# A change to a kernel

A Trainium2 kernel in raw Bass for eight cores. Each change is traced through the code before it is run; then its result is given, and at the end why.

## The inputs

From the reference program:

~~~python
D_MODEL = 1024
BATCH = 1
SEQ = 2048
DEPTH = 1
CHUNK = 64
N_META = 16
MIX_WIDTH = D_MODEL
ATTN_WIDTH = MIX_WIDTH // 2
POOL_WIDTH = MIX_WIDTH - ATTN_WIDTH
HEAD_DIM = 64
N_HEADS = ATTN_WIDTH // HEAD_DIM
POOL_WINDOWS = (2, 4, 8, 16)
N_POOL_GROUPS = len(POOL_WINDOWS)
POOL_GROUP_DIM = POOL_WIDTH // N_POOL_GROUPS
IN_WIDTH = 3 * ATTN_WIDTH + N_HEADS + POOL_WIDTH
D_FF = 128 * int(round(8 * D_MODEL / 3 / 128))
CONV_WIDTH = 3
Q_BLOCK = 128
EPS = 1e-6
NEG_BIG = -1e30
kernel_name = "hybrid_fox_pool_convffn_block"
_drawn_inputs = setup_inputs
def setup_inputs(seed: int = 0) -> dict:
    key = jax.random.key(seed)
    ks = jax.random.split(key, 16)
    f32 = jnp.float32
    n = lambda k, shape, s: (jax.random.normal(k, shape, f32) * s)
    return {
        "x": n(ks[0], (BATCH, SEQ, D_MODEL), 1.0),
        "meta_tokens": n(ks[1], (N_META, D_MODEL), 1.0),
        "norm1_g": 1.0 + n(ks[2], (DEPTH, D_MODEL), 0.02),
        "w_in": n(ks[3], (DEPTH, D_MODEL, IN_WIDTH), D_MODEL ** -0.5),
        "b_f": 3.0 + n(ks[4], (DEPTH, N_HEADS), 0.5),
        "w_pool": n(ks[5], (DEPTH, N_POOL_GROUPS, POOL_GROUP_DIM, POOL_GROUP_DIM), POOL_GROUP_DIM ** -0.5),
        "pool_scale": 1.0 + n(ks[6], (DEPTH, POOL_WIDTH), 0.1),
        "w_out": n(ks[7], (DEPTH, MIX_WIDTH, D_MODEL), MIX_WIDTH ** -0.5),
        "norm2_g": 1.0 + n(ks[8], (DEPTH, D_MODEL), 0.02),
        "w_up": n(ks[9], (DEPTH, D_MODEL, 2 * D_FF), D_MODEL ** -0.5),
        "conv_w": n(ks[10], (DEPTH, CONV_WIDTH, 2 * D_FF), CONV_WIDTH ** -0.5),
        "conv_b": n(ks[11], (DEPTH, 2 * D_FF), 0.01),
        "w_down": n(ks[12], (DEPTH, D_FF, D_MODEL), D_FF ** -0.5),
        "normf_g": 1.0 + n(ks[13], (D_MODEL,), 0.02),
    }
def setup_inputs(seed=0):
    import zlib
    import numpy as np
    out = dict(_drawn_inputs(seed))
    spreads = {}
    factors = {'meta_tokens': 2.872, 'norm1_g': 4.256, 'norm2_g': 4.548, 'conv_b': 8.0, 'normf_g': 2.741}
    for name, (base, spread) in spreads.items():
        noise = np.random.default_rng([zlib.crc32(name.encode()), seed]).standard_normal(out[name].shape)
        drawn = base * np.exp(spread * noise) if base else spread * noise
        out[name] = __import__('jax').numpy.asarray(drawn.astype(out[name].dtype))
    for name, factor in factors.items():
        out[name] = (out[name] * factor).astype(out[name].dtype)
    return out
~~~

## The kernel

This version passes the check below. Parts that the changes do not touch are left out, as marked.

~~~python
from contextlib import ExitStack
import concourse.bass as bass
from concourse import mybir
ALU = mybir.AluOpType
ACT = mybir.ActivationFunctionType
AX_X = mybir.AxisListType.X
F32 = mybir.dt.float32
F32R = mybir.dt.float32r
CORES = 8
P = 128
D = 1024
KT = D // P
SEQ = 2048
META = 16
L = META + SEQ
TILES = L // P + 1
HEADS = 8
HD = 64
PAIRS = HEADS // 2
AW = HEADS * HD
GROUPS = 4
WINDOWS = (2, 4, 8, 16)
FF = 2688
FT = FF // P
# ... lines 25 to 27 left out
OWN = SEQ // CORES
HALO = 2
QN = OWN + HALO
REACH = 16
UN = QN + REACH
BLOCKS = (TILES - 1) // 2
KC = 416
KEY_BLOCKS = [(c, min(KC, L - c)) for c in range(0, L, KC)]
VH = AW // 2 + HEADS // 2
# ... lines 37 to 39 left out
for _name, _n in (("g1", KT), ("g2", KT), ("gf", KT), ("p_scale", GROUPS), ("inv_halo", GROUPS),
                  ("bias", TILES), ("valid", TILES), ("b_f", HEADS), ("conv", 2 * FT * 4)):
# ... lines 42 to 44 left out
STREAM = [("q", m) for m in range(4)]
STREAM += [("u", g) for g in range(GROUPS)] + [("v", i) for i in range(4)] + [("k", m) for m in range(4)]
STREAM += [("pool", 0)] + [("out", m) for m in range(KT)]
MLP = []
for _j in range(FT):
    MLP += [("gate", _j), ("value", _j)] + ([("down", _j - 2)] if _j >= 2 else [])
MLP += [("down", _j) for _j in range(FT - 2, FT)]
STREAM += MLP
AT = {item: i for i, item in enumerate(STREAM)}
STAGED = AT["pool", 0]
EARLY_RAW, FIRST_RAW, LATE_RAW, LATE = 2, 6, 4, AT["out", 3]
ALL_RAW = EARLY_RAW + FIRST_RAW
OUT_EARLY = {3: (AT["pool", 0], AT["out", 0]), 5: (AT["out", 1], AT["out", 2])}
WIDTH = {"v": KT // 2 * VH, "pool": GROUPS * P}
def width(i):
    return WIDTH.get(STREAM[i][0], D)
def raw_slot(i):
    if i >= LATE:
        return ALL_RAW + (i - LATE) % LATE_RAW
# ... lines 64 to 66 left out
def before(slot, i, first=0):
# ... lines 68 to 70 left out
def lo_on_vector(i):
    return i < STAGED or i >= LATE
def lo_count(i):
    return sum(lo_on_vector(j) == lo_on_vector(i) for j in range(i + 1))
def step_splits(j):
    first = AT["gate", 0] + AHEAD if j == 0 else AT["gate", j - 1] + AHEAD + 3
    return list(range(first, min(len(STREAM), AT["gate", j] + AHEAD + 3)))
# ... lines 78 to 88 left out
CHUNKS = len(KEY_BLOCKS)
# ... lines 90 to 101 left out
STORE_ORDER = [0, 1, 3, 2]
AHEAD = 6
FIRST_MAX = {(0, k): [k - 2] for k in range(2, 8)} | {(1, k): [6 + k] for k in range(4)}
FIRST_MAX |= {(1, 4): [10, 11], (1, 5): [12], (1, 6): [13], (1, 7): [14], (2, 0): [15], (2, 1): [16]}
FIRST_TURN, FIRST_SPREAD = (2, 5), (3, 1)
# ... lines 107 to 112 stand in the diff
class Pair:
    def __init__(self, hi, lo):
        self.hi, self.lo = hi, lo
    def part(self, name):
        return self.hi if name == "hi" else self.lo
def encoder_block(nc, i_, out):
    with ExitStack() as ctx:
        def sb(name, shape, dt=F32, at=ctx):
            return at.enter_context(nc.sbuf_tensor(name, shape, dt))
        def sem(name):
            return ctx.enter_context(nc.semaphore(name))
        def pair(name, shape, at=ctx):
            return Pair(sb(name + "_hi", shape, F32R, at), sb(name + "_lo", shape, F32R, at))
        small = sb("small", [P, SMALL_N])
        ident, mask = sb("ident", [P, P]), sb("mask", [P, P])
        ident_r, mask_r = sb("ident_r", [P, P], F32R), sb("mask_r", [P, P], F32R)
        ones, minus, tri = sb("ones", [P, P]), sb("minus", [P, P]), sb("tri", [P, P])
        rstd, rstd_own = sb("rstd", [P, L]), sb("rstd_own", [P, UN])
        token_diag = sb("token_diag", [P, 2 * P])
        rstd_tok = sb("rstd_tok", [P, TILES])
        fz, fe, ftot = (sb(n, [P, TILES, HEADS]) for n in ("fz", "fe", "ftot"))
        gate, gate8 = sb("gate", [P, TILES, HEADS]), sb("gate8", [P, TILES, HEADS])
        halves = sb("halves", [P, P])
        run_first = [sb(f"run_first{e}", [P, QN]) for e in range(2)]
        u32 = sb("u32", [P, GROUPS, UN])
        raw = [sb(f"raw{s}", [P, KT // 2 * VH]) for s in range(EARLY_RAW)]
        def region(size, *layouts):
            made = []
            for layout in layouts:
                with ExitStack() as once:
                    made.append(layout(once))
            sb(f"region{region_count.append(0) or len(region_count)}", [P, size // 4])
            return made
        region_count = []
        first_slots, WK, (k1_odd, slots_a), slots_b = region(
            4 * L * 4,
            lambda at: [pair(f"first{s}", [P, D], at) for s in range(4)],
# ... lines 150 to 160 stand in the diff
        (xo, xo_raw), K32, (raw_late, cat) = region(
            4 * L * 4,
            lambda at: (pair("xo", [P, KT, UN], at), sb("xo_raw", [P, KT, UN], F32, at)),
            lambda at: sb("K32", [P, PAIRS, L], F32, at),
            lambda at: ([sb(f"raw_late{s}", [P, D], F32, at) for s in range(LATE_RAW)],
                        pair("cat", [P, KT, QN], at)))
        (xo_sq, _, raw_first), V32, (h2, sq2, xg, up, cv) = region(
            TILES * HEADS * VD * 4,
            lambda at: (sb("xo_sq", [P, KT, UN], F32, at), sb("gap", [P, 5 * HEADS * VD - KT * UN], F32, at),
                        [sb(f"raw_first{s}", [P, KT // 2 * VH], F32, at) for s in range(FIRST_RAW)]),
            lambda at: sb("V32", [P, TILES, HEADS, VD], F32, at),
            lambda at: (sb("h2", [P, KT, QN], F32, at), sb("sq2", [P, 4, QN], F32, at), pair("xg", [P, KT, QN], at),
# ... lines 173 to 186 stand in the diff
        (x_raw, x_sq), (Q1, Q2), (x_own, hid) = region(
            2 * KT * (META + 2 * P) * 4,
            lambda at: (sb("x_raw", [P, KT, META + 2 * P], F32, at), sb("x_sq", [P, KT, META + 2 * P], F32, at)),
            lambda at: (sb("Q1", [P, HEADS, QN], F32R, at), sb("Q2", [P, HEADS, QN], F32R, at)),
            lambda at: (sb("x_own", [P, KT, QN], F32, at), [pair(f"hid{s}", [P, OWN], at) for s in range(2)]))
        top = fe[:, 0, 0:4]
        q32, (shift_hi, diag) = region(
            PAIRS * QN * 4,
            lambda at: sb("q32", [P, PAIRS, QN], F32, at),
            lambda at: (sb("shift_hi", [P, QN], F32R, at), sb("diag", [P, QN], F32, at)))
        bank = [ctx.enter_context(nc.psum_tensor(f"bank{b}", [P, 512], F32)) for b in range(8)]
# ... lines 198 to 211 left out
        proj_done, proj_out, v_done, v_out = sem("proj_done"), sem("proj_out"), sem("v_done"), sem("v_out")
# ... lines 213 to 215 left out
        khi_done, klo_done = [sem(f"khi_done{s}") for s in range(2)], sem("klo_done")
# ... lines 217 to 222 left out
        sums_set, recip_done, sums_spread, norm_done = (sem(n) for n in (
            "sums_set", "recip_done", "sums_spread", "norm_done"))
        pool_step, d_done, dhi_done, dlo_done = sem("pool_step"), sem("d_done"), sem("dhi_done"), sem("dlo_done")
# ... lines 226 to 229 left out
        up_done, up_out, tap_set, tap_done = sem("up_done"), sem("up_out"), sem("tap_set"), sem("tap_done")
        conv_done = [sem(f"conv_done{w}") for w in range(2)]
        silu_done, prod_done, hid_hi, hid_lo = (sem(n) for n in ("silu_done", "prod_done", "hid_hi", "hid_lo"))
        dn_done, y_done, y_added, sqf_done, sqf_added, statf_done = (sem(n) for n in (
            "dn_done", "y_done", "y_added", "sqf_done", "sqf_added", "statf_done"))
        meanf, rootf, rstdf, y_gained, y_normed, y_normed_last = (sem(n) for n in (
            "meanf", "rootf", "rstdf", "y_gained", "y_normed", "y_normed_last"))
        y_stored = [sem(f"y_stored{m}") for m in range(KT // 2)]
        block = ctx.enter_context(nc.Block())
        Q_UNIT, U_UNIT, KEY_UNIT = 0, PAIRS, PAIRS + GROUPS
        PROJ_UNITS = KEY_UNIT + len(KEY_BLOCKS) * PAIRS
        ALL_V, ALL_S = len(V_UNITS), HEADS * NS
        def const(name, n=None):
            c = small[:, SMALL[name]]
            return c if n is None else c[:, n:n + 1]
        def taps(j, w):
            c0 = SMALL["conv"].start + 4 * (2 * j + w)
# ... lines 247 to 249 left out
        def weights(i):
# ... lines 251 to 253 left out
            if kind == "v":
                return WV, n * (KT // 2 * VH)
            return slots[pair_slot(i)], 0
        def normed(part):
            if part == 0:
                return xo, xo_raw, xo_sq, slice(0, UN), rstd_own[:, :]
            c0, n = block_cols(part - 1)
            r0 = META if part > 1 and part % 2 else 0
            return xT[(part - 1) % 2], x_raw, x_sq, slice(r0, r0 + n), rstd[:, c0:c0 + n]
        def tile_cols(t):
            b = 0 if t == 0 else (t - 1) // 2
            c0 = normed(b + 1)[3].start + frames(t)[0] - block_cols(b)[0]
            return xT[b % 2], slice(c0, c0 + P)
        def key_used(x):
            b, k = KEY_ITEMS[x]
            return (xk_used, b * (KT - 1) + k + 1) if k < KT - 1 else (proj_done, KEY_UNIT + (b + 1) * PAIRS)
# ... lines 270 to 272 left out
        def used(i):
            kind, n = STREAM[i]
            return {"q": (proj_done, Q_UNIT + n + 1), "u": (proj_done, U_UNIT + n + 1), "pool": (map_done, GROUPS),
                    "out": (out_done, n + 1), "gate": (up_done, 2 * n + 1), "value": (up_done, 2 * n + 2),
                    "down": (dn_done, n + 1)}[kind]
        def head_rows(h):
            return (slice(0, HD), 64, 96) if h % 2 == 0 else (slice(HD, P), 0, 32)
# ... lines 280 to 283 left out
        def chunk_cols(c):
            return slice(KEY_BLOCKS[c][0], sum(KEY_BLOCKS[c]))
        def lows(h):
            return CHUNKS + h
        def units_before(b):
            return sum(2 * len(block_tiles(x)) for x in range(b))
        @block.sync
        def _(sp):
            def load_weights(i):
                kind, n = STREAM[i]
                last = before(raw_slot, i)
                if STAGED <= i < STAGED + EARLY_RAW:
                    sp.wait_ge(xklo_done, len(KEY_ITEMS))
                elif last is not None:
                    sp.wait_ge(*lo_sem(last))
                elif i >= LATE:
                    sp.wait_ge(klo_done, lows(HEADS - 1))
                s = raw_slot(i)
                sp.dma_start(raw[s][:, 0:width(i)], i_["w_" + kind][n]).then_inc(raw_landed[s], 16)
# ... lines 303 to 313 left out
            def load_key_item(x):
# ... lines 315 to 319 left out
                sp.dma_start(key_raw(x), i_["xk"][x][:, 0:n]).then_inc(xk_landed[x % KEY_RAW], 16)
            def copy_keys(h):
                sp.wait_ge(khi_done[h % 2], CHUNKS * (h // 2 + 1))
                if h == 1:
                    sp.wait_ge(proj_done, PROJ_UNITS)
                sp.dma_start(K1[h % 2][other_half(h), :].bitcast(F32), K2[h % 2][head_rows(h)[0], :].bitcast(F32)) \
# ... lines 326 to 328 left out
            load_weights(AT["q", 0])
            load_own(1)
            for i in range(AT["q", 1], AT["u", 2]):
                load_weights(i)
            load_x(0, 0)
            load_x(0, 1)
            for i in range(AT["u", 2], AT["k", 0]):
                load_weights(i)
# ... lines 337 to 344 stand in the diff
            for i in range(STAGED, OUT_EARLY[5][0]):
                load_weights(i)
            for h in range(1, HEADS):
                copy_keys(h)
                if h == 3:
                    for i in OUT_EARLY[5]:
                        load_weights(i)
            for i in range(LATE, LATE + LATE_RAW):
                load_weights(i)
            sp.wait_ge(score_done, ALL_S)
            sp.dma_start(x_own[:, :, :], i_["x_own"]).then_inc(own_landed, 16)
            for i in range(LATE + LATE_RAW, len(STREAM)):
                load_weights(i)
# ... lines 358 to 365 left out
        @block.gpsimd
        def _(pool):
            def split_lo(i):
                w, w0 = weights(i)
                part = slice(w0, w0 + width(i))
                pool.wait_ge(w_hi, i + 1)
                nc.gpsimd.tensor_tensor(w.lo[:, part], raw[raw_slot(i)][:, 0:width(i)], w.hi[:, part].bitcast(F32),
                                        ALU.subtract).then_inc(w_lo_pool, 1)
            def after(i):
                pool.wait_ge(*lo_sem(i))
            for t, value in ((ident, 0.0), (mask, 0.0), (tri, 1.0)):
                nc.gpsimd.memset(t[:, :], value).then_inc(consts, 1)
# ... lines 378 to 390 left out
            def key_rows(s):
                nc.gpsimd.memset(K2[s][other_half(s), :].bitcast(F32), 1.0).then_inc(k_rows, 1)
                pool.wait_ge(k_rows, s + 1)
            def key_lo(h):
                rows = head_rows(h)[0]
                pool.wait_ge(khi_done[h % 2], CHUNKS * (h // 2 + 1))
# ... lines 397 to 415 stand in the diff
                steps += 1
                instruction.then_inc(pool_step, 1)
                pool.wait_ge(pool_step, steps)
            def windows(g):
                u, now, width_now, k = u32[:, g, :], u32[:, g, :], 1, 0
                while width_now < WINDOWS[g]:
                    first = 2 * width_now - 1
                    then(nc.gpsimd.tensor_tensor(wsum[k % 2][:, first:UN], now[:, first:UN],
                                                 now[:, first - width_now:UN - width_now], ALU.add))
                    now, width_now, k = wsum[k % 2], 2 * width_now, k + 1
                mean = wsum[k % 2]
                then(nc.gpsimd.tensor_scalar(mean[:, REACH + 1:UN], now[:, REACH + 1:UN], 1.0 / WINDOWS[g], None,
                                             ALU.mult))
                then(nc.gpsimd.tensor_tensor(mean[:, REACH:REACH + 1], now[:, REACH:REACH + 1], const("inv_halo", g),
                                             ALU.mult))
# ... lines 431 to 446 stand in the diff
                        split_lo(i)
                    after(OUT_EARLY[h][-1])
            for m in range(KT // 2 - 1):
                pool.wait_ge(sqf_done, m + 1)
                nc.gpsimd.tensor_tensor(sqf[:, 2 * m, :], sqf[:, 2 * m, :], sqf[:, 2 * m + 1, :], ALU.add) \
                    .then_inc(sqf_added, 1)
            pool.wait_ge(rstdf, 1)
            pool.wait_ge(y_gained, 2 * (GAIN_ORDER.index(KT // 2 - 1) + 1))
            y = h2[:, KT - 2:KT, HALO:QN]
            factors = rstd[:, 0:OWN].rearrange("p (e c) -> p e c", e=1).to_broadcast([P, 2, OWN])
            nc.gpsimd.tensor_tensor(y, y, factors, ALU.mult).then_inc(y_normed_last, 1)
        @block.scalar
        def _(act):
            def split_hi(i):
                w, w0 = weights(i)
                act.wait_ge(raw_landed[raw_slot(i)], 16 * raw_uses(i))
                kind, _ = STREAM[i]
                if kind == "k":
                    act.wait_ge(proj_done, KEY_UNIT)
                elif kind != "v":
                    last = before(pair_slot, i)
# ... lines 468 to 474 stand in the diff
                        act.wait_ge(score_done, ALL_S)
                nc.scalar.activation(w.hi[:, w0:w0 + width(i)], raw[raw_slot(i)][:, 0:width(i)], ACT.Copy) \
                    .then_inc(w_hi, 1)
            def landed(part, half):
                act.wait_ge(xo_landed[half] if part == 0 else x_landed[half], 16 * max(1, part))
            def squares(part, half):
                k0, k1 = HALVES[half]
                _, xr, xq, cols, _ = normed(part)
                n = cols.stop - cols.start
# ... lines 484 to 487 left out
            def x_hi(part, half):
                k0, k1 = HALVES[half]
                to, xr, _, cols, _ = normed(part)
                n = cols.stop - cols.start
                landed(part, half)
                if part > 2:
                    act.wait_ge(v_done, units_before(part - 2))
                for k in range(k0, k1):
                    nc.scalar.activation(to.hi[:, k, cols], xr[:, k, 0:n], ACT.Copy, scale=const("g1", k)) \
                        .then_inc(xhi_done, 1)
            def key_x_hi(x):
                k, to = KEY_ITEMS[x][1], xk[x % KEY_SLOTS]
                n = KEY_BLOCKS[KEY_ITEMS[x][0]][1]
                act.wait_ge(xk_landed[x % KEY_RAW], 16 * (x // KEY_RAW + 1))
                if x < EARLY_ITEMS:
                    act.wait_ge(v_done, units_before(BLOCKS - 1))
                elif x < KEY_SLOTS:
                    act.wait_ge(v_done, ALL_V)
# ... lines 506 to 512 left out
            def values_out(b, units):
                act.wait_ge(token_done, b + 2)
                act.wait_ge(v_ones_set, 1)
                for v in units:
                    t, e = V_UNITS[v]
                    act.wait_ge(v_done, v + 1)
# ... lines 519 to 523 left out
            def query_hi(m, copy):
                q, to = q32[:, m, :], (Q2, Q1)[copy]
                act.wait_ge(proj_out, Q_UNIT + m + 1)
                for h in (2 * m, 2 * m + 1):
                    rows = head_rows(h)[0]
                    nc.scalar.activation(to[rows, h, :], q[rows, :], ACT.Copy).then_inc(qhi_done, 1)
            def key_hi(h, c):
                rows, cols = head_rows(h)[0], chunk_cols(c)
                if h >= 2 and c == 0:
                    act.wait_ge(score_done, NS * (h - 1))
                elif h < 2:
                    act.wait_ge(proj_out, KEY_UNIT + PAIRS * c + 1)
                nc.scalar.activation(K2[h % 2][rows, cols], K32[rows, h // 2, cols], ACT.Copy) \
                    .then_inc(khi_done[h % 2], 1)
            def exps(h, n):
# ... lines 539 to 542 left out
                nc.scalar.activation(prob[s % PROBS][:, c0:QN], score_ps[s % 3][:, c0:QN], ACT.Exp, scale=SCALE,
                                     bias=gate[:, n, h:h + 1]).then_inc(exp_done, 1)
            def copy_o(h):
                rows = head_rows(h)[0]
# ... lines 547 to 550 left out
                else:
                    act.wait_ge(sums_set, 1)
                nc.scalar.activation(o_sb[rows, :], o_ps[h % 2][0:HD, 0:QN], ACT.Copy).then_inc(o_copied, 1)
                nc.scalar.activation(sums[row:row + 1, :], o_ps[h % 2][HD:VD, 0:QN], ACT.Copy).then_inc(o_copied, 1)
            def cat_split(k):
# ... lines 556 to 559 left out
                nc.scalar.activation(cat.hi[:, k, :], cat32[:, k, :], ACT.Copy).then_inc(cat_hi, 1)
# ... lines 561 to 567 left out
            split_hi(AT["q", 0])
            x_hi(0, 1)
            split_hi(AT["q", 1])
            split_hi(AT["q", 2])
            squares(0, 0)
            squares(0, 1)
            split_hi(AT["q", 3])
            split_hi(AT["u", 0])
            roots(0)
            x_hi(1, 0)
            split_hi(AT["u", 1])
            x_hi(1, 1)
            split_hi(AT["u", 2])
            squares(1, 0)
            squares(1, 1)
            split_hi(AT["u", 3])
            split_hi(AT["v", 0])
            split_hi(AT["v", 1])
            roots(1)
            split_hi(AT["v", 2])
            split_hi(AT["v", 3])
            for b in range(BLOCKS):
                units = range(units_before(b), units_before(b + 1))
                if b + 1 < BLOCKS:
# ... lines 592 to 597 left out
                    if 2 <= b < 6:
                        split_hi(AT["k", b - 2])
# ... lines 600 to 624 left out
            for c in range(CHUNKS - 2, CHUNKS):
                key_hi(0, c)
            for c in range(CHUNKS - 2, CHUNKS):
                key_hi(1, c)
            act.wait_ge(gate_done, 6)
            act.wait_ge(proj_out, PROJ_UNITS)
            for h in range(HEADS):
                for n in range(NS):
                    exps(h, n)
                    if 1 <= h < HEADS - 1 and n < CHUNKS - 1:
                        key_hi(h + 1, n + 1)
                    if h + 2 < HEADS and n == NS - 1:
                        key_hi(h + 2, 0)
# ... lines 638 to 647 stand in the diff
                        if n == 2:
                            act.wait_ge(klo_done, lows(HEADS - 1))
                        if 2 <= n < 5:
                            cat_split(n - 2)
                        if n in (6, 8, 10, 12):
                            cat_split(PAIRS + (n - 6) // 2)
            copy_o(HEADS - 1)
            split_hi(LATE)
            split_hi(LATE + 1)
            split_hi(LATE + 2)
            cat_split(PAIRS - 1)
            split_hi(LATE + 3)
            done = LATE + 4
# ... lines 661 to 664 left out
            for m in range(KT):
# ... lines 666 to 671 left out
                if m < KT - 2:
                    split_hi(done)
                    done += 1
            split_hi(done)
# ... lines 676 to 678 left out
            for i in range(done, AT["gate", 0] + AHEAD):
                split_hi(i)
            def first_tap(j, w):
# ... lines 682 to 685 left out
                nc.scalar.activation(cv[w][j % 2][:, :], up[w][:, 2:QN], ACT.Identity, scale=t[2], bias=t[3]) \
                    .then_inc(tap_set, 1)
            for j in range(FT):
                ahead = step_splits(j)
                for i in ahead[:1]:
                    split_hi(i)
                s = j % 2
                if j == FT - 1:
                    for w in range(2):
                        first_tap(j, w)
                act.wait_ge(conv_done[0], j + 1)
                nc.scalar.activation(cv[0][s][:, :], cv[0][s][:, :], ACT.Silu).then_inc(silu_done, 1)
# ... lines 698 to 709 stand in the diff
                    y = h2[:, k, HALO:QN]
                    nc.scalar.activation(y, y, ACT.Copy, scale=const("gf", k)).then_inc(y_gained, 1)
            for m in range(KT // 2):
                act.wait_ge(y_added, m + 1)
                nc.scalar.activation(sqf[:, 2 * m:2 * m + 2, :], h2[:, 2 * m:2 * m + 2, HALO:QN], ACT.Square) \
# ... lines 715 to 721 left out
        @block.vector
        def _(dve):
            def split_lo(i):
                w, w0 = weights(i)
                part = slice(w0, w0 + width(i))
                dve.wait_ge(w_hi, i + 1)
                nc.vector.tensor_tensor(w.lo[:, part], raw[raw_slot(i)][:, 0:width(i)], w.hi[:, part].bitcast(F32),
                                        ALU.subtract).then_inc(w_lo_dve, 1)
            def x_lo(part, half):
                to, xr, _, cols, _ = normed(part)
                n = cols.stop - cols.start
                for k in range(*HALVES[half]):
                    dve.wait_ge(xhi_done, KT * part + k + 1)
                    nc.vector.scalar_tensor_tensor(to.lo[:, k, cols], xr[:, k, 0:n], const("g1", k),
                                                   to.hi[:, k, cols].bitcast(F32), ALU.mult, ALU.subtract) \
                        .then_inc(xlo_done, 1)
            def key_x_lo(x):
                k, to = KEY_ITEMS[x][1], xk[x % KEY_SLOTS]
                n = KEY_BLOCKS[KEY_ITEMS[x][0]][1]
                dve.wait_ge(xkhi_done, x + 1)
                nc.vector.scalar_tensor_tensor(to.lo[:, 0:n], key_raw(x), const("g1", k), to.hi[:, 0:n].bitcast(F32),
                                               ALU.mult, ALU.subtract).then_inc(xklo_done, 1)
            def add_squares(part):
                _, _, xq, cols, _ = normed(part)
                n = cols.stop - cols.start
# ... lines 747 to 752 left out
            def factors(part):
# ... lines 754 to 756 left out
                nc.vector.tensor_scalar(factor, stat_ps[:, 0:n], 1.0 / D, EPS, ALU.mult, ALU.add).then_inc(mean_done, 1)
                dve.wait_ge(root_done, part + 1)
                nc.vector.reciprocal(factor, factor).then_inc(rstd_done, 1)
            def token_factors(b):
                dve.wait_ge(rstd_done, b + 2)
                tiles = block_tiles(b)
                for step, group in enumerate(([tiles[0:1]] if b == 0 else []) + [tiles[-2:]]):
# ... lines 764 to 766 left out
                    nc.vector.tensor_tensor(kept, rstd[:, c0:c0 + n * P].rearrange("p (t c) -> p t c", t=n),
                                            ident[:, :].rearrange("p (t c) -> p t c", t=1).to_broadcast([P, n, P]),
                                            ALU.mult).then_inc(token_step, 1)
# ... lines 770 to 772 left out
            def queries_out(m):
                dve.wait_ge(rstd_done, 1)
                dve.wait_ge(proj_done, Q_UNIT + m + 1)
                nc.vector.tensor_tensor(q32[:, m, :], own_ps[(Q_UNIT + m) % 6][:, 0:QN], rstd_own[:, REACH:UN],
                                        ALU.mult).then_inc(proj_out, 1)
            def pools_out(g):
                dve.wait_ge(proj_done, U_UNIT + g + 1)
                nc.vector.tensor_tensor(u32[:, g, :], own_ps[(U_UNIT + g) % 6][:, 0:UN], rstd_own[:, :],
                                        ALU.mult).then_inc(proj_out, 1)
            def keys_out(b, m):
                (c0, n), w = KEY_BLOCKS[b], PAIRS * b + m
                dve.wait_ge(rstd_done, BLOCKS + 1)
                dve.wait_ge(proj_done, KEY_UNIT + w + 1)
                nc.vector.tensor_tensor(K32[:, m, c0:c0 + n], key_ps[w % 6][:, 0:n], rstd[:, c0:c0 + n],
                                        ALU.mult).then_inc(proj_out, 1)
# ... lines 788 to 804 left out
            def tops(h):
# ... lines 806 to 809 left out
                nc.vector.tensor_tensor(diag[:, 0:2 * P].rearrange("p (t c) -> p t c", t=2),
                                        ident[:, :].rearrange("p (t c) -> p t c", t=1).to_broadcast([P, 2, P]),
                                        top[:, 0:2].rearrange("p (t c) -> p t c", c=1).to_broadcast([P, 2, P]),
                                        ALU.mult).then_inc(diag_done, 1)
                nc.vector.tensor_scalar(diag[:, 2 * P:QN], ident[:, P - HALO:P], top[:, 2:3], None, ALU.mult) \
                    .then_inc(diag_done, 1)
            def shifts(h):
                _, hi, lo = head_rows(h)
# ... lines 818 to 821 left out
                nc.vector.tensor_tensor(Q2[lo:lo + 1, h, :], turn_ps[lo:lo + 1, 0:QN],
                                        shift_hi[lo:lo + 1, :].bitcast(F32), ALU.subtract).then_inc(shift_done, 1)
            def reciprocals(p, x, n=1):
                dve.wait_ge(o_copied, 4 * (p + 1))
                part = slice(x * QN // RECIPS, (x + n) * QN // RECIPS)
                nc.vector.reciprocal(sums[64:P, part], sums[64:P, part]).then_inc(recip_done, n)
            def normalise(p):
                dve.wait_ge(sums_spread, p + 1)
                nc.vector.tensor_tensor(cat32[:, p, :], o_sb[:, :], turn_ps[:, 0:QN], ALU.mult).then_inc(norm_done, 1)
            def map_out(g):
                dve.wait_ge(map_done, g + 1)
                nc.vector.tensor_scalar(cat32[:, PAIRS + g, :], map_ps[g % 2][:, 0:QN], const("p_scale", g), None,
                                        ALU.mult).then_inc(map_read, 1)
            def cat_lows(x):
                k = CAT_ORDER[x]
                dve.wait_ge(cat_hi, x + 1)
                nc.vector.tensor_tensor(cat.lo[:, k, :], cat32[:, k, :], cat.hi[:, k, :].bitcast(F32),
                                        ALU.subtract).then_inc(cat_lo, 1)
# ... lines 840 to 847 left out
            split_lo(AT["q", 0])
# ... lines 849 to 861 left out
            split_lo(AT["u", 2])
            queries_out(3)
            split_lo(AT["u", 3])
            add_squares(1)
            pools_out(0)
            split_lo(AT["v", 0])
            split_lo(AT["v", 1])
# ... lines 869 to 873 left out
            split_lo(AT["v", 2])
            split_lo(AT["v", 3])
            pools_out(3)
            for b in range(BLOCKS):
# ... lines 878 to 880 left out
                if b + 1 < BLOCKS:
# ... lines 882 to 884 left out
                    if 2 <= b < 6:
                        split_lo(AT["k", b - 2])
            for x in range(EARLY_ITEMS):
                key_x_lo(x)
            dve.wait_ge(v_out, ALL_V)
            b_f = const("b_f").rearrange("p (t h) -> p t h", t=1).to_broadcast([P, TILES, HEADS])
# ... lines 891 to 895 left out
            nc.vector.tensor_tensor(fz[:, :, :], fe[:, :, :], fz[:, :, :], ALU.subtract).then_inc(f_step, 1)
            dve.wait_ge(f_step, 3)
            def by_tile(name):
                return const(name).rearrange("p (t h) -> p t h", h=1).to_broadcast([P, TILES, HEADS])
            nc.vector.tensor_tensor(fz[:, :, :], fz[:, :, :], by_tile("valid"), ALU.mult).then_inc(f_ready, 1)
            def gates():
                dve.wait_ge(f_summed, 1)
                f_sums = turn_ps[:, 0:2 * TILES * HEADS].rearrange("p (s t h) -> p s t h", s=2, h=HEADS)
                nc.vector.tensor_copy(ftot[:, :, :], f_sums[:, 1, :, :]).then_inc(f_step, 1)
                dve.wait_ge(f_step, 4)
                for h in range(HEADS):
                    nc.vector.tensor_tensor_scan(fe[:, :, h], ftot[:, :, h], ftot[:, :, h], 0.0, ALU.add, ALU.max) \
                        .then_inc(f_step, 1)
                dve.wait_ge(f_step, 4 + HEADS)
                nc.vector.tensor_tensor(gate[:, :, :], f_sums[:, 0, :, :], fe[:, :, :], ALU.add).then_inc(gate_done, 1)
                dve.wait_ge(gate_done, 1)
                nc.vector.tensor_tensor(gate[:, :, :], gate[:, :, :], ftot[:, :, :], ALU.subtract).then_inc(gate_done, 1)
                dve.wait_ge(gate_done, 2)
                nc.vector.tensor_tensor(gate[:, :, :], gate[:, :, :], by_tile("bias"), ALU.add).then_inc(gate_done, 1)
                dve.wait_ge(gate_done, 3)
                dve.wait_ge(f_act, 4)
                nc.vector.tensor_scalar(gate8[:, :, :], gate[:, :, :], 1.0 / SCALE, None, ALU.mult).then_inc(gate_done, 3)
                dve.wait_ge(gate_done, 6)
            def query_lo(m):
                dve.wait_ge(qhi_done, 4 * (m + 1))
                for h in (2 * m, 2 * m + 1):
                    rows = head_rows(h)[0]
                    nc.vector.tensor_tensor(Q1[other_half(h), h, :], q32[rows, m, :], Q2[rows, h, :].bitcast(F32),
                                            ALU.subtract).then_inc(qlo_done, 1)
# ... lines 925 to 934 left out
            for m in range(PAIRS):
# ... lines 936 to 942 left out
                keys_out(CHUNKS - 1, m)
            for h in range(HEADS):
                for n in range(NS):
                    if INV_AT.get(h // 2 - 1) == (h, n):
                        normalise(h // 2 - 1)
                    if h + 1 < HEADS:
# ... lines 949 to 954 left out
                    if h and h % 2 == 0 and n in RECIP_AT:
                        reciprocals(h // 2 - 1, RECIP_AT.index(n))
                    if h == HEADS - 1:
# ... lines 958 to 964 left out
            split_lo(LATE)
            normalise(PAIRS - 1)
            cat_lows(KT - 1)
            split_lo(LATE + 1)
            def xg_lows(m):
                dve.wait_ge(xg_hi, m + 1)
                nc.vector.scalar_tensor_tensor(xg.lo[:, m, :], h2[:, m, :], const("g2", m),
                                               xg.hi[:, m, :].bitcast(F32), ALU.mult, ALU.subtract) \
# ... lines 973 to 980 left out
            for m in range(KT):
# ... lines 982 to 989 left out
                if m < KT - 2:
                    split_lo(LATE + 2 + m)
# ... lines 992 to 994 left out
            split_lo(LATE + KT)
            dve.wait_ge(stat2_done, 1)
            nc.vector.tensor_scalar(rstd[:, 0:QN], turn_ps[:, 0:QN], 1.0 / D, EPS, ALU.mult, ALU.add).then_inc(mean2, 1)
            dve.wait_ge(root2, 1)
            nc.vector.reciprocal(rstd[:, 0:QN], rstd[:, 0:QN]).then_inc(rstd2, 1)
            dve.wait_ge(rstd2, 1)
# ... lines 1001 to 1006 stand in the diff
                if j == FT - 1:
                    dve.wait_ge(tap_set, w + 1)
                else:
                    dve.wait_ge(up_out, u + 1)
                    if w == 1 and j >= 2:
                        dve.wait_ge(hid_lo, j - 1)
                    nc.vector.tensor_scalar(to[:, :], up[w][:, 2:QN], t[2], t[3], ALU.mult, ALU.add) \
                        .then_inc(tap_done, 1)
                taps_before = 2 * u - (w if j == FT - 1 else -1)
                for tap in (1, 0):
                    if tap == 0 or j < FT - 1:
                        dve.wait_ge(tap_done, taps_before + 1 - tap)
                    nc.vector.scalar_tensor_tensor(to[:, :], up[w][:, tap:OWN + tap], t[tap], to[:, :], ALU.mult,
                                                   ALU.add).then_inc(tap_done if tap else conv_done[w], 1)
            def hidden_lo(j):
# ... lines 1022 to 1034 stand in the diff
                if j == FT - 1:
# ... lines 1036 to 1051 stand in the diff
            for m in range(KT // 2):
                dve.wait_ge(y_done, 2 * m + 2)
                y = h2[:, 2 * m:2 * m + 2, HALO:QN]
                nc.vector.tensor_tensor(y, y_ps[m][:, :].rearrange("p (e c) -> p e c", e=2), y, ALU.add) \
                    .then_inc(y_added, 1)
            dve.wait_ge(statf_done, 1)
            nc.vector.tensor_scalar(rstd[:, 0:OWN], turn_ps[:, 0:OWN], 1.0 / D, EPS, ALU.mult, ALU.add).then_inc(meanf, 1)
# ... lines 1059 to 1062 left out
            for m in range(KT // 2 - 1):
                dve.wait_ge(y_gained, 2 * (GAIN_ORDER.index(m) + 1))
                y = h2[:, 2 * m:2 * m + 2, HALO:QN]
                nc.vector.tensor_tensor(y, y, factors_f, ALU.mult).then_inc(y_normed, 1)
        @block.tensor
        def _(pe):
# ... lines 1069 to 1075 left out
            def project(u, i, c0):
                w, w0 = weights(i)
                pe.wait_ge(*lo_sem(i))
                if u >= 6:
                    pe.wait_ge(proj_out, u - 5)
                for k in range(KT):
                    if u == 0:
                        pe.wait_ge(xlo_done, k + 1)
                    mm = split_products(own_ps[u % 6][:, 0:UN - c0], w, w0, lambda b, k: xo.part(b)[:, k, c0:UN], [k],
                                        k == 0, k == KT - 1)
                mm.then_inc(proj_done, 1)
            def stats(part):
                _, _, xq, cols, _ = normed(part)
                n = cols.stop - cols.start
# ... lines 1090 to 1095 left out
            def values(b):
                pe.wait_ge(xlo_done, KT * (b + 2))
                for v in range(units_before(b), units_before(b + 1)):
# ... lines 1099 to 1104 left out
                    else:
                        pe.wait_ge(proj_out, v + 3)
                    x, cols = tile_cols(t)
                    for k in range(KT):
                        for y, (a, c) in enumerate(PASSES):
                            w0 = (e * KT + k) * VH
                            mm = nc.tensor.matmul(v_ps[v % 4][:, 0:VH], x.part(a)[:, k, cols], WV.part(c)[:, w0:w0 + VH],
                                                  start=k == 0 and y == 0, stop=k == KT - 1 and y == 2)
                    mm.then_inc(v_done, 1)
            def key_bank(w):
                if w < 2:
                    pe.wait_ge(proj_out, KEY_UNIT - 1 + w)
                elif w < 6:
                    pe.wait_ge(v_out, ALL_V - 5 + w)
                else:
                    pe.wait_ge(proj_out, KEY_UNIT + w - 5)
            def key_products(b, m, k):
                w, n, x = PAIRS * b + m, KEY_BLOCKS[b][1], xk[(KT * b + k) % KEY_SLOTS]
# ... lines 1123 to 1149 left out
            def mask_future(ps, n):
                c0 = frames(n)[0] - (L - QN)
# ... lines 1152 to 1155 left out
            def maxima(h, x):
                n, c0 = MAX_ORDER[x], first_query(MAX_ORDER[x])
                m, k0 = NS * h + x, frames(n)[0]
                if x == 0 and h == 0:
                    pe.wait_ge(proj_out, KEY_UNIT + PAIRS * (CHUNKS - 1))
# ... lines 1161 to 1163 left out
                pe.wait_ge(khi_done[h % 2], CHUNKS * (h // 2) + chunk_of(n) + 1)
# ... lines 1165 to 1169 left out
                mm = nc.tensor.matmul(ps[:, c0:QN], K2[h % 2][:, k0:k0 + P], Q2[:, h, c0:QN], start=True, stop=True)
# ... lines 1171 to 1186 left out
            def spread_sums(p):
                pe.wait_ge(recip_done, RECIPS * (p + 1))
                pe.wait_ge(shift_done, 2 * min(HEADS, 2 * p + 5))
                nc.tensor.matmul(turn_ps[:, 0:QN], halves[:, :], sums[:, :], start=True, stop=True) \
                    .then_inc(sums_spread, 1)
            def scores(h, n):
                s, c0, k0 = NS * h + n, first_query(n), frames(n)[0]
                if n == 0:
                    pe.wait_ge(shift_done, 2 * (h + 1))
                    pe.wait_ge(klo_done, lows(h))
                    pe.wait_ge(kdup_done[h % 2], 16 * (h // 2 + 1))
                    pe.wait_ge(qlo_done, HEADS)
                if s < 3:
                    pe.wait_ge(proj_out, PROJ_UNITS - 2 + s)
# ... lines 1201 to 1213 left out
            def map_pool(g):
# ... lines 1215 to 1219 left out
                w, _ = weights(i)
                split_products(map_ps[g % 2][:, 0:QN], w, 0, lambda b, k: dd.part(b)[:, k, :], [g]) \
                    .then_inc(map_done, 1)
            def mix(m, order, first, last):
# ... lines 1224 to 1229 left out
                w, _ = weights(i)
# ... lines 1231 to 1296 left out
            def up_tile(j, w, ks=range(KT)):
# ... lines 1298 to 1303 left out
                pair_w, _ = weights(i)
# ... lines 1305 to 1311 left out
            def down_tile(j):
# ... lines 1313 to 1315 left out
                w, _ = weights(i)
# ... lines 1317 to 1335 left out
                    up_tile(j, ("gate", "value").index(kind))
# ... lines 1337 to 1344 left out
def host(inputs):
# ... lines 1346 to 1374 left out
    for c in range(CORES):
        off = OWN * (CORES - 1 - c)
        xT = np.zeros((D, L), np.float32)
        xT[:, off:] = x[:L - off].T
        xT = xT.reshape(KT, P, L).transpose(1, 0, 2)
# ... lines 1380 to 1399 left out
def kernel(**inputs):
# ... lines 1401 to 1411 left out
    rows = [r.results[c]["out"].transpose(2, 1, 0).reshape(OWN, D) for c in range(CORES)]
    return np.concatenate(rows, axis=0).reshape(1, SEQ, D)
~~~

## The check

Each version is built for the chip and then run in the instruction-level simulator with its race detector on. The run must end, and the outputs must be finite and agree with the reference within bounds. A version can fail by a data race, a semaphore race, a deadlock, NaN or inf, wrong values, a read of memory that it has not written, or a refusal by the build. The simulator fills memory that was never written with NaN and refuses most reads of bytes that still belong to an earlier tile.

## Change 1, to the kernel above

~~~diff
--- before.py
+++ after.py
@@ -107,6 +107,7 @@
 HALVES = [(0, KT // 2), (KT // 2, KT)]
 KEY_ITEMS = [(b, k) for b in range(len(KEY_BLOCKS)) for k in range(KT)]
 KEY_SLOTS, KEY_RAW = 10, 4
+KEY_LOADS = [1, 2, 4, 5]
 EARLY_ITEMS = 5
 def first_query(n):
     return max(0, frames(n)[0] - (L - QN))
@@ -150,11 +151,12 @@
             lambda at: pair("WK", [P, 4 * D], at),
             lambda at: (sb("K11", [P, L], F32R, at), [pair(f"slot_a{s}", [P, D], at) for s in range(3)]),
             lambda at: [pair("slot_b", [P, D], at)])
-        WV, (k1_even, K2, slots_c), slots_d = region(
+        WV, (k1_even, K2, slots_c), (_, wsum), slots_d = region(
             2 * 2 * KT * VH * 4,
             lambda at: pair("WV", [P, 2 * KT * VH], at),
             lambda at: (sb("K10", [P, L], F32R, at), [sb(f"K2{s}", [P, L], F32R, at) for s in range(2)],
                         [pair("slot_c", [P, D], at)]),
+            lambda at: (sb("under_wsum", [P, 3 * L], F32, at), [sb(f"wsum{s}", [P, UN], F32, at) for s in range(2)]),
             lambda at: [pair(f"slot_d{s}", [P, D], at) for s in range(3)])
         K1 = [k1_even, k1_odd]
         slots = first_slots + slots_c + slots_a + slots_d + slots_b
@@ -173,14 +175,13 @@
                         [sb(f"up{w}", [P, QN], F32, at) for w in range(2)],
                         [[sb(f"cv{w}{s}", [P, OWN], F32, at) for s in range(2)] for w in range(2)]))
         raw = raw + raw_first + raw_late
-        xT, xk, (prob, o_sb, sums, cat32, dd, wsum, run_second) = region(
+        xT, xk, (prob, o_sb, sums, cat32, dd, run_second) = region(
             2 * KT * (META + 4 * P) * 4,
             lambda at: [pair("xT0", [P, KT, META + 2 * P], at), pair("xT1", [P, KT, 2 * P], at)],
             lambda at: [pair(f"xk{s}", [P, KC], at) for s in range(KEY_SLOTS)],
             lambda at: ([sb(f"prob{s}", [P, QN], F32, at) for s in range(PROBS)], sb("o_sb", [P, QN], F32, at),
                         sb("sums", [P, QN], F32, at),
                         sb("cat32", [P, KT, QN], F32, at), pair("dd", [P, GROUPS, QN], at),
-                        [sb(f"wsum{s}", [P, UN], F32, at) for s in range(2)],
                         [sb(f"run_second{e}", [P, QN], F32, at) for e in range(2)]))
         run = [run_first, run_second]
         sqf = cat32[:, :, 0:OWN]
@@ -337,8 +338,8 @@
             for b in range(1, BLOCKS):
                 load_x(b, 0)
                 load_x(b, 1)
-                if b < 5:
-                    load_weights(AT["k", b - 1])
+                if b in KEY_LOADS:
+                    load_weights(AT["k", KEY_LOADS.index(b)])
             for x in range(len(KEY_ITEMS)):
                 load_key_item(x)
             copy_keys(0)
@@ -397,19 +398,6 @@
                 nc.gpsimd.tensor_tensor(K1[h % 2][rows, :], K32[rows, h // 2, :], K2[h % 2][rows, :].bitcast(F32),
                                         ALU.subtract).then_inc(klo_done, 1)
                 pool.wait_ge(klo_done, lows(h))
-            pool.wait_ge(v_done, ALL_V)
-            for s in range(2):
-                key_rows(s)
-            rows = head_rows(0)[0]
-            for c in range(CHUNKS):
-                pool.wait_ge(khi_done[0], c + 1)
-                cols = chunk_cols(c)
-                nc.gpsimd.tensor_tensor(K1[0][rows, cols], K32[rows, 0, cols], K2[0][rows, cols].bitcast(F32),
-                                        ALU.subtract).then_inc(klo_done, 1)
-                pool.wait_ge(klo_done, c + 1)
-            pool.wait_ge(proj_out, PROJ_UNITS)
-            nc.gpsimd.memset(sums[:, :], 1.0).then_inc(sums_set, 1)
-            pool.wait_ge(sums_set, 1)
             steps = 0
             def then(instruction):
                 nonlocal steps
@@ -431,16 +419,29 @@
                 nc.gpsimd.tensor_tensor(u[:, REACH:UN], mean[:, REACH:UN], u[:, REACH:UN], ALU.subtract) \
                     .then_inc(d_done, 1)
                 pool.wait_ge(d_done, g + 1)
-            key_lo(1)
+            pool.wait_ge(v_done, ALL_V)
+            for s in range(2):
+                key_rows(s)
+            pool.wait_ge(proj_out, KEY_UNIT)
             for g in range(GROUPS):
                 windows(g)
-            key_lo(2)
+            rows = head_rows(0)[0]
+            for c in range(CHUNKS):
+                pool.wait_ge(khi_done[0], c + 1)
+                cols = chunk_cols(c)
+                nc.gpsimd.tensor_tensor(K1[0][rows, cols], K32[rows, 0, cols], K2[0][rows, cols].bitcast(F32),
+                                        ALU.subtract).then_inc(klo_done, 1)
+                pool.wait_ge(klo_done, c + 1)
+            pool.wait_ge(proj_out, PROJ_UNITS)
+            nc.gpsimd.memset(sums[:, :], 1.0).then_inc(sums_set, 1)
+            pool.wait_ge(sums_set, 1)
+            key_lo(1)
             for g in range(GROUPS):
                 pool.wait_ge(dhi_done, g + 1)
                 nc.gpsimd.tensor_tensor(dd.lo[:, g, :], u32[:, g, REACH:UN], dd.hi[:, g, :].bitcast(F32),
                                         ALU.subtract).then_inc(dlo_done, 1)
             pool.wait_ge(dlo_done, GROUPS)
-            for h in range(3, HEADS):
+            for h in range(2, HEADS):
                 key_lo(h)
                 if h in OUT_EARLY:
                     for i in OUT_EARLY[h]:
@@ -468,7 +469,7 @@
                     if last is not None:
                         act.wait_ge(*used(last))
                     elif i == STAGED:
-                        act.wait_ge(v_done, ALL_V)
+                        act.wait_ge(d_done, GROUPS)
                     elif STAGED < i < STAGED + 4:
                         act.wait_ge(proj_done, PROJ_UNITS)
                     elif i >= STAGED:
@@ -638,10 +639,10 @@
                     for done in COPY_AT:
                         if COPY_AT[done] == (h, n):
                             copy_o(done)
-                    if h + 1 in OUT_EARLY and n in (8, 10):
-                        split_hi(OUT_EARLY[h + 1][(n - 8) // 2])
-                    if h == 1 and n >= 8 and n < 8 + GROUPS:
-                        g = n - 8
+                    if h + 1 in OUT_EARLY and n in (13, 15):
+                        split_hi(OUT_EARLY[h + 1][(n - 13) // 2])
+                    if h == 0 and 3 <= n < 3 + GROUPS:
+                        g = n - 3
                         act.wait_ge(d_done, g + 1)
                         nc.scalar.activation(dd.hi[:, g, :], u32[:, g, REACH:UN], ACT.Copy).then_inc(dhi_done, 1)
                     if h == HEADS - 1:
@@ -698,12 +699,15 @@
                 if j == FT - 1:
                     act.wait_ge(rstd2, 1)
                     nc.scalar.activation(gate8[:, 0, 0:1], ones[:, 0:1], ACT.Sqrt)
-                for i in ahead[1:]:
+                late = 2 if j == 0 else len(ahead)
+                for i in ahead[1:late]:
                     split_hi(i)
                 act.wait_ge(prod_done, j + 1)
                 if j >= 2:
                     act.wait_ge(dn_done, j - 1)
                 nc.scalar.activation(hid[s].hi[:, :], cv[1][s][:, :], ACT.Copy).then_inc(hid_hi, 1)
+                for i in ahead[late:]:
+                    split_hi(i)
             def gains(m):
                 act.wait_ge(sqf_done, m + 1)
                 for k in (2 * m, 2 * m + 1):
@@ -1001,6 +1005,8 @@
             def scale_up(j, w):
                 u = 2 * j + w
                 dve.wait_ge(up_done, u + 1)
+                if j == 1:
+                    dve.wait_ge(conv_done[w], j)
                 nc.vector.tensor_tensor(up[w][:, :], up_ps[u % 3][:, 0:QN], rstd[:, 0:QN], ALU.mult).then_inc(up_out, 1)
             def convolve(j, w):
                 u, to, t = 2 * j + w, cv[w][j % 2], taps(j, w)
@@ -1022,13 +1028,28 @@
                 dve.wait_ge(hid_hi, j + 1)
                 nc.vector.tensor_tensor(hid[j % 2].lo[:, :], cv[1][j % 2][:, :], hid[j % 2].hi[:, :].bitcast(F32),
                                         ALU.subtract).then_inc(hid_lo, 1)
+            def product(j):
+                dve.wait_ge(silu_done, j + 1)
+                dve.wait_ge(conv_done[1], j + 1)
+                nc.vector.tensor_tensor(cv[1][j % 2][:, :], cv[0][j % 2][:, :], cv[1][j % 2][:, :], ALU.mult) \
+                    .then_inc(prod_done, 1)
             scale_up(0, 0)
             scale_up(0, 1)
-            for i in range(LATE + KT + 1, AT["gate", 0] + AHEAD):
+            split_lo(AT["gate", 2])
+            convolve(0, 0)
+            scale_up(1, 0)
+            split_lo(AT["value", 2])
+            convolve(0, 1)
+            scale_up(1, 1)
+            product(0)
+            for i in step_splits(0)[:1]:
                 split_lo(i)
-            for j in range(FT):
+            hidden_lo(0)
+            for i in step_splits(0)[1:]:
+                split_lo(i)
+            for j in range(1, FT):
                 ahead = step_splits(j)
-                if j:
+                if j > 1:
                     scale_up(j, 0)
                 for i in ahead[:1]:
                     split_lo(i)
@@ -1036,16 +1057,13 @@
                     hidden_lo(j - 1)
                     scale_up(j, 1)
                 convolve(j, 0)
-                if 1 <= j < FT - 1:
+                if 1 < j < FT - 1:
                     scale_up(j, 1)
                     hidden_lo(j - 1)
                 for i in ahead[1:2]:
                     split_lo(i)
                 convolve(j, 1)
-                dve.wait_ge(silu_done, j + 1)
-                dve.wait_ge(conv_done[1], j + 1)
-                nc.vector.tensor_tensor(cv[1][j % 2][:, :], cv[0][j % 2][:, :], cv[1][j % 2][:, :], ALU.mult) \
-                    .then_inc(prod_done, 1)
+                product(j)
                 for i in ahead[2:]:
                     split_lo(i)
             hidden_lo(FT - 1)
~~~

### Trace

1. Hunks in order.
- `KEY_LOADS = [1, 2, 4, 5]`: constant for the SP loop.
- WV region: a third layout adds `under_wsum` `[P, 3 * L]` and two `wsum` `[P, UN]`.
- xT/xk region: `wsum` leaves, so `run_second` moves down.
- SP: k2 and k3 weights load one block later.
- GpSimd: `windows` runs before head 0's low parts and before the `sums` memset; dd.lo comes before `key_lo(2)`; the loop starts at 2.
- ScalarE `split_hi(STAGED)`: wait becomes `d_done`.
- ScalarE head loop: early splits at n = 13, 15; dd.hi at h = 0, n = 3..6.
- ScalarE MLP: in j = 0, `ahead[2:]` follows `hid_hi`.
- VectorE `scale_up`: new `conv_done` wait for j = 1.
- VectorE: j = 0 peeled, `product` factored out, loop from 1.

2. Space and offsets. VH = 256 + 4 = 260, so the region is 2·2·8·260·4 = 33280 bytes. K10, K20 and K21 take 3·2064·4 = 24768; slot_c takes 8192, ending at 32960. The new layout puts `wsum` at 24768 and needs about 2·274·4 = 2192 more, ending near 26960. It fits. Four layouts unpack into four names. `wsum` lies clear of K10, K20 and K21, inside WV.lo (16640..33280) and slot_c.hi (24768..28864).

3. Can `windows` write `wsum` while WV is still read? The pool first executes `pool.wait_ge(v_done, ALL_V)`, and every reader of WV.lo is a value matmul counted by `v_done`. The matmuls themselves followed the WV splits. Closed.

4. Is `u32` ready? `pool.wait_ge(proj_out, KEY_UNIT)` is a wait for 8: four `queries_out` and four `pools_out`, all VectorE increments. The Trainium skill's TensorE page states that VectorE's queue is strict FIFO, and the `keys_out` increments come later in that program. So 8 covers all four u groups. The constant `inv_halo` sits in `small`, whose DMA wait is left out; the scaled ScalarE copies of `g1`, which feed those projections, already read `small`.

5. Can slot_c.hi be written over a live `wsum`? `split_hi(STAGED)` now waits `d_done >= 4`. The last `d_done` increment belongs to the subtract that reads `mean`, a `wsum`, after all earlier steps were waited for through `pool_step`. The dropped `v_done` wait is implied, since the pool waited for it before `windows`. The slot formula is left out, but `slots = first_slots + slots_c + slots_a ...` and the `proj_done` wait for the next three items agree with slot_c. K2 and K1[0] do not overlap `wsum`, so `key_hi` needs no new wait.

6. Does the move of `run_second` expose xk? It lands about 2,200 bytes lower, possibly on other xk bytes. The name `run_first` and `if h + 1 < HEADS` indicate that head 1's maxima are formed during head 0's loop; the exact writes are left out. Before that loop VectorE runs `keys_out(CHUNKS - 1, m)` for all pairs, each after its `proj_done`, so every xk matmul is complete. The other operands in that layout keep their offsets.

7. Key loads. SP order becomes x1, k0, x2, k1, x3, x4, k2, x5, k3, x6. ScalarE, at block b, splits k(b-2) for b = 2..5. Could x4 wait for a split that needs k2? ScalarE asks for k2 only at b = 4 and k3 at b = 5, within code that advances x block b+1. Both loads precede x6, and their raw slots are released by earlier lows. `KEY_LOADS.index(b)` gives 0, 1, 2, 3. The reads are still in the same ScalarE and VectorE positions, before the same `values_out` calls, and `raw_landed` orders each load before its read. No cycle or overwrite is added.

8. dd parts. At (0,3) ScalarE waits `d_done >= 1`, at (0,6) `>= 4`. `windows` needs only v_done, its own memsets and proj_out 8, none dependent on the head loop. dd.hi overlays xk, but ScalarE waited `proj_out, PROJ_UNITS` before the loop. The pool then does head 0's five chunks, `sums`, `key_lo(1)` (klo 6), and dd.lo after dhi_done 1..4. `key_lo(1)` needs five `khi_done[1]`, issued before the loop. Scores of head 0 need klo 5, produced before dd.lo waits. Head 1 needs 6, also before. `key_lo(2)` needs `khi_done[0] >= 10`, whose last copies come at h = 1, n = 3. No cycle. K1[1] aliases WK and is still preceded by the `PROJ_UNITS` wait.

9. Early splits. FIRST_MAX goes up to 16, so NS should be 17 and n = 15 exists. At h = 2 items pool 0 and out 0 are split; at h = 4 out 1 and out 2. The pool's lows follow `key_lo(3)` and `key_lo(5)`, whose keys finish at n = 3 of h = 2 and h = 4. SP loads out 1 after `copy_keys(3)`, waiting for the low of pool 0. The position of `map_pool` in the TensorE loop is left out; if it stood before the scores of (2,13), a hang would follow. The pool's `h = 3` placement does not suggest so early a use.

10. MLP splits. `step_splits(0)` is G0+6..G0+8: down0, gate3, value3. `step_splits(1)` is down1, gate4. The removed prologue loop covered LATE+9 = G0+4 and G0+5, exactly gate2 and value2, now split by name. VectorE order: gate2, value2, down0, gate3, value3, down1, so `w_lo_dve` counting holds.

11. Circular wait in j = 0? ScalarE: down0 hi, conv_done[0] 1, silu, gate3 hi, prod_done 1, hid_hi, value3 hi. VectorE: both scale-ups and convolutions, product(0) (needs silu), down0 lo, hidden_lo(0) (needs hid_hi), gate3 lo, value3 lo. Each wait points to an earlier item. With four late raw slots, value3's load needs gate2's low and down1's needs value2's, both already issued.

12. Does `scale_up(1, 0)` overwrite `up[0]` under `convolve(0, 0)`? `dve.wait_ge(conv_done[w], j)` waits for 1, raised by its final tap. The same holds for w = 1. It also needs `up_done` 3 and 4; TensorE's u = 2 and 3 use up_ps[2] and up_ps[0], the latter released by the first scale-up. For j = 2 `product(1)` has already waited for both taps (silu_done 2 implies conv_done[0] 2).

13. Counts. `tap_done` before u = 1 is 2, its first operation makes 3 = taps_before. In j = 1 the guards `j > 1` and `1 < j` skip the scale-ups and `hidden_lo(0)`, already done. j = 2 does hidden_lo(1); j = 20 does hidden_lo(19) in its own branch. `convolve(2, 0)` rewrites cv[0][0], last read by product(0), completed before hidden_lo(0) passed `hid_hi`.

14. The riskiest new access is `wsum` under WV and slot_c, closed by `v_done, ALL_V` before it and `d_done, GROUPS` after it. The residual doubt is the unseen placement of `map_pool`. No printed line yields a fault, so the forecast is a pass.

Verdict before the run: it passes the check (chance of passing: 87 in 100).

### Result

The version passed the check. It also gave the right result on a Trainium2 chip.

## Why change 1 passed

A near version failed with a data race:

~~~text
RaceCondition: Single-core race (core 0)
WRITE(up0) without proper synchronization with prior op READ(up0) which is DVE instruction #507, but this WRITE is only synchronized with DVE instructions through #506.
Prior Instruction I-3069 : DVE TensorScalarPtr wait:S[tap_done]>=2 out=[dt.float32@cv00_set:[[256, 128], [1, 256]]] in=[dt.float32@up0_set:[[258, 128], [1, 256]], dt.float32@small_set+74:[[242, 128], [1, 1]], dt.float32@cv00_set:[[256, 128], [1, 256]]] op0=AluOpType.mult reverse0=False op1=AluOpType.add reverse1=False apply_transpose=False is_tensor_scalar_addr=False is_scalar_tensor_tensor=True is_tensor_tensor_scan=False negate_second_output=False  update:S[conv_done0]++1
[cut]
~~~

From that version to this one:

~~~diff
--- before.py
+++ after.py
@@ -237,5 +237,5 @@
             "meanf", "rootf", "rstdf", "y_gained", "y_normed", "y_normed_last"))
         y_stored = [sem(f"y_stored{m}") for m in range(KT // 2)]
-        print('sbuf remaining per partition', nc.sbuf_bytes_remaining if not callable(nc.sbuf_bytes_remaining) else nc.sbuf_bytes_remaining(), nc.sbuf_base, nc.sbuf_top, nc.sbuf_usable_end if not callable(nc.sbuf_usable_end) else nc.sbuf_usable_end()); block = ctx.enter_context(nc.Block())
+        block = ctx.enter_context(nc.Block())
         Q_UNIT, U_UNIT, KEY_UNIT = 0, PAIRS, PAIRS + GROUPS
         PROJ_UNITS = KEY_UNIT + len(KEY_BLOCKS) * PAIRS
@@ -1006,4 +1006,6 @@
                 u = 2 * j + w
                 dve.wait_ge(up_done, u + 1)
+                if j == 1:
+                    dve.wait_ge(conv_done[w], j)
                 nc.vector.tensor_tensor(up[w][:, :], up_ps[u % 3][:, 0:QN], rstd[:, 0:QN], ALU.mult).then_inc(up_out, 1)
             def convolve(j, w):
~~~

The place that could most easily break is the peeled j = 0 prologue on VectorE. It now runs `convolve(0, 0)` and directly after it `scale_up(1, 0)`, which rewrites the single buffer `up[0]`. The last tap of `convolve(0, 0)` reads `up[0]`, writes `cv[0][0]` and increments `conv_done[0]`. The race detector does not count VectorE's queue order as ordering that read before the next write; it asks for a wait.

The lines that hold it are `if j == 1:` with `dve.wait_ge(conv_done[w], j)`: `conv_done[0]` at 1 means the last read of `up0` has completed, and the same holds for `up1`.

The near version lacks only those two lines, apart from a debugging print. Its message names the pair: the write to `up0` is ordered only through DVE instruction #506, while the read is #507, the instruction with `wait:S[tap_done]>=2` and `update:S[conv_done0]++1`.

In the kernel before the change, `scale_up(1, 0)` opened the second trip of the loop, after the product of trip 0 had waited `silu_done` and `conv_done[1]`. ScalarE's Silu waits `conv_done[0]`, so both reads were covered. From j = 2 on, `product(j - 1)` still gives that order. That the detector asks for synchronization on one engine too comes from the message; the skill's DRAIN warning, about a read after a write, agrees in spirit.

The trace in hindsight. The forecast was right, and step 12 decided it: it asks whether `scale_up(1, 0)` overwrites `up[0]` and closes on the new wait. Step 14 nevertheless ranked "`wsum` under WV and slot_c" as the riskiest access; the near version's run points to `up0`.



Steps 5, 6, 7 and 9 rested partly on left-out lines: the slot formula, the placement of the first maxima, the raw-slot and key waits, and the position of `map_pool`. For this version the pass settles, in the simulator, the doubt about `map_pool` and those about slot_c, `run_second` and the key loads; the chip run gave the right result too.

To carry over. When a peeled or reordered iteration moves a write of a single-buffered tile directly behind the same engine's last read of it, check that a semaphore wait or an explicit drain covers that last read, especially where an intervening step used to supply it.
